# A change to a kernel

A Trainium2 kernel in raw Bass. Each change is traced through the code before it is run; then its result is given, and at the end why.

## The inputs

From the reference program:

~~~python
D_MODEL = 2048
BATCH = 1
SEQ = 256
DEPTH = 1
MIX_WIDTH = D_MODEL
POOL_WIDTH = MIX_WIDTH // 2
POOL_WINDOWS = (2, 4, 8, 16)
POOL_GROUP = POOL_WIDTH // len(POOL_WINDOWS)
ATTN_WIDTH = MIX_WIDTH - POOL_WIDTH
HEAD_DIM = 128
N_HEADS = ATTN_WIDTH // HEAD_DIM
DILATED_PATTERNS = ((128, 1), (512, 4), (2048, 16))
MAX_WINDOW = max(w for w, _ in DILATED_PATTERNS)
Q_BLOCK = 128
IN_WIDTH = POOL_WIDTH + 3 * ATTN_WIDTH
D_FF = 4 * D_MODEL
NORM_EPS = 1e-6
N_MEM = 256
D_MIX = D_MODEL
D_DELTA = D_MIX // 2
D_CONV = D_MIX - D_DELTA
DN_HEADS = 8
DN_HEAD_DIM = D_DELTA // DN_HEADS
DN_CONV_W = 4
DN_CHUNK = 64
CF_CONV_W = 31
XA_HEADS = 4
XA_HEAD_DIM = D_MODEL // XA_HEADS
D_FF_2 = 4 * D_MODEL
EPS = 1e-6
D_IN = 4 * D_DELTA + 2 * DN_HEADS + 2 * D_CONV
_drawn_inputs = setup_inputs
def setup_inputs(seed=0):
    out = dict(first_inputs(seed))
    for name, value in second_inputs(seed + 1).items():
        if name != "x":
            out[name + "_2"] = value
    return out
def setup_inputs(seed=0):
    import zlib
    import numpy as np
    out = dict(_drawn_inputs(seed))
    spreads = {}
    factors = {'norm_mix_g_2': 3.596,
     'dn_norm_g_2': 8.0,
     'cf_dw_b_2': 3.221,
     'cf_ln_g_2': 20.3,
     'cf_ln_b_2': 23.556,
     'norm_xa_g_2': 8.0,
     'norm_mem_g_2': 8.0,
     'norm_mlp_g_2': 12.62,
     'norm_final_g_2': 22.649}
    for name, (base, spread) in spreads.items():
        noise = np.random.default_rng([zlib.crc32(name.encode()), seed]).standard_normal(out[name].shape)
        drawn = base * np.exp(spread * noise) if base else spread * noise
        out[name] = __import__('jax').numpy.asarray(drawn.astype(out[name].dtype))
    for name, factor in factors.items():
        out[name] = (out[name] * factor).astype(out[name].dtype)
    return out
~~~

## The kernel

This version passes the check below. Parts that the changes do not touch are left out, as marked.

~~~python
from contextlib import ExitStack
import numpy as np
import concourse.bass as bass
from concourse import mybir
F32 = mybir.dt.float32
F32R = mybir.dt.float32r
ACT = mybir.ActivationFunctionType
ALU = mybir.AluOpType
AX_X = mybir.AxisListType.X
P = 128
T = 256
TT = T // P
# ... lines 13 to 18 left out
COLS = 1024
BANK = 512
STEP = 2
# ... lines 22 to 25 left out
HEADS = 8
HD = 128
CHUNK = 64
# ... lines 29 to 34 left out
XHD = D // XHEADS
# ... lines 36 to 38 left out
LEVELS = 6
# ... lines 40 to 68 left out
class Own:
    def __init__(self, eng, sem):
        self.eng, self.sem, self.n = eng, sem, 0
    def mark(self, ins):
        self.n += 1
        ins.then_inc(self.sem, 1)
    def wait(self):
        self.eng.wait_ge(self.sem, self.n)
def build(nc, x, mem, vectors, squares, alibi, pool_avg, w_in, pool_w, pool_scale, w_out, w_up, w_down,
          final_g, w_in2, a_log, dt_bias, w_out2, wq, wk, wv, wo, w1, w2, final_g2, out):
    ctx = ExitStack()
    with ctx:
# ... lines 81 to 93 left out
        SQ = at("squares", [P, 11, P], 112)
# ... lines 95 to 103 left out
        IDENT, TRI, SAME, NEGMASK, ONES = (SQ[:, n, :] for n in range(5))
# ... lines 105 to 170 left out
        LT = units_at("lower_t", 5)
        ATT = units_at("attn_t", 4)
        XT = units_at("inverse_t", 3)
        PAIRS = HEADS
        XP = at("inverse", [P, PAIRS, P], slot(0))
        XM = at("inverse_half", [P, PAIRS, P], slot(0) + 4)
        WL = at("level_product", [P, PAIRS, P], slot(7))
        XN = at("inverse_half_t", [P, PAIRS, P], slot(7) + 4)
        OFF_DIAGONAL = at("level_masks", [P, LEVELS - 2, P], slot(10) + 4)
# ... lines 180 to 224 left out
        ps = ctx.enter_context(nc.psum_tensor("ps", [P, 8, BANK], F32))
# ... lines 226 to 269 left out
        dve_own = sem("dve_own")
# ... lines 271 to 330 left out
        w_done = sem("w_done")
        wl_ready = sem("wl_ready")
        xw_done = sem("xw_done")
        inv_done = sem("inv_done")
        inv_a = sem("inv_a")
        inv_b = sem("inv_b")
# ... lines 337 to 482 left out
        def dw_vec(n, c):
            k = CONV * QK_TILES + n * HEADS + c
            return VEC[:, 1, k:k + 1]
        def dw_tap(j, c):
            k = j * HEADS + c
# ... lines 488 to 493 stand in the diff
            sp.dma_start(SQ[:, 0, :], squares[:, 0, :]).then_inc(gains_landed, 16)
            sp.dma_start(VEC_RAW[:, 0, :], vectors[0]).then_inc(gains_landed, 16)
            def load(s, src):
                if s >= NRAW:
# ... lines 498 to 504 left out
            def load_x(n, first, end):
                cols = slice(first * P, end * P)
                sp.dma_start(X[:, :, cols], x.rearrange("(t p) d -> p t d", p=P)[:, :, cols]).then_inc(x_landed[n], 16)
            def load_mlp(m, s0, p_m, h, up, down):
                rows = down.rearrange("(h s j p) n -> h s p j n", h=2, j=STEP, p=P)
                for half in range(2):
# ... lines 511 to 519 left out
                    for d in range(2):
                        for k in range(HK // STEP):
                            load(h0 + 4 * PS + d * (HK // STEP) + k, rows[half, k, :, :, d * COLS:(d + 1) * COLS])
# ... lines 523 to 552 left out
            sp.dma_start(OFF_DIAGONAL[:], squares[:, 11:, :]).then_inc(sq_landed, 16)
# ... lines 554 to 575 left out
        def _(pool):
# ... lines 577 to 585 left out
            def root(n, width, power=None, times=None):
                cols = slice(TT * n, TT * n + TT)
                power = halves[:, 0:TT] if power is None else power
                pool.wait_ge(sq_done, TT * (n + 1))
                own.mark(pool.tensor_scalar(ms[:, cols], ss[:, cols], 1.0 / width, EPS, ALU.mult, ALU.add))
                own.wait()
                pool.wait_ge(halves_ready, 2)
                last = pool.tensor_tensor(rstd[:, cols], ms[:, cols], power, ALU.pow)
                if times is not None:
                    own.mark(last)
                    own.wait()
                    last = pool.tensor_tensor(rstd[:, cols], rstd[:, cols], rstd[:, TT * times:TT * times + TT], ALU.mult)
# ... lines 598 to 626 left out
            own.mark(pool.tensor_scalar(l2[:], l2[:], EPS, None, ALU.add))
            own.wait()
            for n in range(2):
                own.mark(pool.tensor_tensor(l2r[:, n, :], l2[:, n, :], halves[:, 0:U16], ALU.pow))
# ... lines 631 to 666 left out
            for t in range(TT):
                col = slice(TT * N_F2 + t, TT * N_F2 + t + 1)
                part = ss_part[:, t:t + 1]
# ... lines 670 to 678 left out
        def _(pe):
            def gains_turn():
                pe.wait_ge(gains_landed, 32)
                pe.transpose(ps[:, 0, 0:P], VEC_RAW[:, 0, :], IDENT).then_inc(vec_turned, 1)
# ... lines 683 to 835 left out
            def turn_rows(src, group, done):
                for c in range(HEADS):
                    for t in range(TT):
                        last = pe.transpose(ps[:, 4 * group + c // 2, (c % 2) * T + t * P:(c % 2) * T + (t + 1) * P], src(c, t), IDENT)
# ... lines 840 to 845 left out
            def turn_probs(h):
# ... lines 847 to 850 left out
                pe.transpose(ps[:, 2 + s, 0:P], S1[:, s, 0:P], IDENT)
                pe.transpose(ps[:, 2 + s, P:T], S1[:, s, P:T], IDENT)
                pe.transpose(ps[:, 2 + s, T:NS], S1[:, s, T:NS], IDENT).then_inc(probs_turned, 1)
# ... lines 854 to 904 left out
            gemm_pass(S_OUT, P_OUT, during_out_a, H_OUT)
            gemm_pass(S_OUT + PS, P_OUT + 1)
            mlp(0, S_MLP, P_MLP, H_MLP)
            def turn_back(src, group, done):
                for t in range(TT):
# ... lines 910 to 918 stand in the diff
                    stationary(H_IN2)
                    pe.wait_ge(ba_split, 2)
                    for f in range(KT):
                        if f:
                            pe.matmul(ps[0:NBA, 4, 0:T], BAW[:, f, 0:NBA], HLO[:, f, :], start=False, stop=False)
# ... lines 924 to 927 left out
                elif (k, j) == (PS - 1, 0):
                    pe.wait_ge(ba_columns, 1)
                    for t in range(TT):
                        last = pe.transpose(ps[:, 5, 2 * t * NBA:2 * (t + 1) * NBA], BAT[0:2 * NBA, t * P:(t + 1) * P], IDENT[0:2 * NBA, 0:2 * NBA])
                    last.then_inc(ba_turned, 1)
            def during_k(k, j):
                if (k, j) == (5, 0):
# ... lines 935 to 940 left out
                    for n in range(T // CHUNK):
                        r = CHUNK * (n % 2)
                        last = pe.matmul(ps[:, n % 2, 32 + n // 2 * HEADS:32 + (n // 2 + 1) * HEADS], ONES[r:r + CHUNK, :],
                                         gate[r:r + CHUNK, n // 2, :], start=True, stop=True)
                    last.then_inc(gate_summed, 1)
            def during_v(k, j):
                if (k, j) == (2, 0):
                    left(P_IN2 + 1)
                    pe.transpose(ps[0:U16, 4, 0:P], gcs[:].rearrange("p t h -> p (t h)"), IDENT).then_inc(rows_ready, 1)
            def during_z(k, j):
                if (k, j) == (1, 0):
                    left(P_IN2 + 2)
                    pe.wait_ge(silu_ready, 2)
                    turn_back(COUT, 0, conv_back)
            def during_ga(k, j):
# ... lines 956 to 962 stand in the diff
                if k == 2:
                    left(P_IN2 + 3)
                    pe.wait_ge(qn_ready, 1)
                    turn_rows(lambda h, t: QTOK[:, t, h * HD:(h + 1) * HD], 1, qk2_turned)
                elif k == 3:
# ... lines 968 to 982 left out
                        t, h = u // HEADS, u % HEADS
                        last = pe.matmul(ps[:, 4 + u // 4, (u % 4) * P:(u % 4 + 1) * P],
                                         KT2[:, h, t * P:(t + 1) * P], with_[:, h, t * P:(t + 1) * P], start=True, stop=True)
                    last.then_inc(gram_done, 1)
            def during_gb(k, j):
# ... lines 988 to 1003 stand in the diff
                if k == 4:
                    pe.wait_ge(ht_lo, KT * (H_MEM + 1))
                    pe.wait_ge(v_ready, 1)
                    for u in range(U16):
                        t, h = u // HEADS, u % HEADS
                        last = pe.matmul(ps[:, 4 + u // 4, (u % 4) * P:(u % 4 + 1) * P], XT[:, u, :], VTOK[:, t, h * HD:(h + 1) * HD], start=True, stop=True)
                    last.then_inc(uw_done, 1)
                elif k == 5:
                    pe.wait_ge(uw_ready, 1)
                    pe.wait_ge(kbg_ready, 1)
                    for h in range(HEADS):
                        for t in range(TT):
                            last = pe.matmul(ps[:, 4 + h // 2, (h % 2) * T + t * P:(h % 2) * T + (t + 1) * P],
                                             KBG[:, t, h, :], XT[:, t * HEADS + h, :], start=True, stop=True)
                    last.then_inc(uw_done, 1)
            def during_wk1(k, j):
# ... lines 1020 to 1022 left out
                t, r = n // 2, CHUNK * (n % 2)
                rows = slice(r, r + CHUNK)
                if k == 0:
                    return
                if k % 2 == 0:
# ... lines 1028 to 1031 left out
                    other = slice(CHUNK - r, P - r)
                    for h in range(HEADS):
                        tokens = slice(t * P + r, t * P + r + CHUNK)
                        pe.matmul(ps[rows, 4 + h // 4, (h % 4) * P:(h % 4 + 1) * P], WT[:, h, tokens], ST[:, h, :], start=True, stop=True)
                        last = pe.matmul(ps[other, 6 + h // 4, (h % 4) * P:(h % 4 + 1) * P], QT2[:, h, tokens], ST[:, h, :], start=True, stop=True)
                    last.then_inc(ws_done, 1)
                else:
# ... lines 1039 to 1044 left out
                    if n + 1 < T // CHUNK:
                        for h in range(HEADS):
                            last = pe.matmul(ps[:, 4 + h // 4, (h % 4) * P:(h % 4 + 1) * P], KTOK[rows, t, h * HD:(h + 1) * HD], U[rows, t, h, :], start=True, stop=True)
# ... lines 1048 to 1087 left out
            pe.wait_ge(inv_a, 2)
# ... lines 1089 to 1106 left out
            def xturn(h, b0):
                pe.wait_ge(xprobs, h + 1)
                for k in range(TT):
                    for q in range(TT):
                        last = pe.transpose(ps[:, b0 + 2 + h % 2, k * T + q * P:k * T + (q + 1) * P], PX[:, h % 2, q, k * P:(k + 1) * P], IDENT)
# ... lines 1112 to 1162 left out
        def _(act):
            own = Own(act, act_own)
            def split_next(s):
# ... lines 1166 to 1171 left out
                act.activation(WHI[:, s % NSPLIT], RAW[:, s % NRAW], ACT.Copy).then_inc(hi_ready, 1)
# ... lines 1173 to 1177 left out
            def split_tiles(h, g, first, end, group):
                for k in range(first, end):
                    act.wait_ge(turned, TURNED[h] + k // 2 + 1)
                    v = ps[:, 4 * group + (k % 8) // 2, (k % 2) * T:(k % 2 + 1) * T]
                    if g is None:
                        act.activation(HHI[:, k, :], v, ACT.Copy).then_inc(ht_hi, 1)
                    else:
                        act.activation(HHI[:, k, :], v, ACT.Copy, scale=gain(g(k))).then_inc(ht_hi, 1)
            def split_blocks(h, g0, half):
                wait_landed(act, (h, half))
                for m in range(KT // 2):
                    k = KT // 2 * half + m
                    act.activation(HHI[:, k, :].rearrange("p (j r) -> p j r", r=SIDE),
                                   blocks_of((h, half))[1][:, :, :, m, :].rearrange("p t i r -> p (t i) r"), ACT.Copy, scale=gain(g0 + k)).then_inc(ht_hi, 1)
            def left(s_end, p, t, dst, func=ACT.Copy, norm=None):
# ... lines 1193 to 1197 left out
                scale = 1.0
                if norm is not None:
                    act.wait_ge(rstd_ready, norm + 1)
                    scale = rstd_of(norm, t)
                act.activation(dst, ps[:, g:g + 2, :].rearrange("p b n -> p (b n)"), func, scale=scale).then_inc((out0, out1)[t], 1)
# ... lines 1203 to 1205 left out
            def mlp(m, s_m, p_m, norm, h, g_of):
                for half in range(2):
                    s0, p0, q0 = s_m + half * HALF_STEPS, p_m + half * HALF_PASSES, 8 * m + 4 * half
                    def hidden_hi(p):
                        act.wait_ge(hidden_squared, q0 + p + 1)
                        for t in range(TT):
                            act.activation(AHI[:, 8 * p:8 * p + 8, t * P:(t + 1) * P].rearrange("p m (i r) -> p m i r", r=SIDE),
                                           RS[:, t].rearrange("p i m r -> p m i r"), ACT.Copy).then_inc(at_hi, 1)
# ... lines 1214 to 1235 left out
            def turned_probs(h):
# ... lines 1237 to 1240 left out
                act.activation(PT1[:, s, :], ps[:, 2 + s, 0:NS], ACT.Copy).then_inc(pt_ready, 1)
# ... lines 1242 to 1247 left out
            act.activation(WHI[:, 0, 0], RAW[:, 0, 0], ACT.Copy).then_inc(first_hi, 1)
            act.wait_ge(raw_landed[0], 16)
            act.activation(WHI[:, 0, 1], RAW[:, 0, 1], ACT.Copy).then_inc(hi_ready, 1)
            split_tiles(H_IN, lambda k: G_IN + k, STEP, 2 * STEP, 1)
            for n in range(4):
                for k in range(PS):
# ... lines 1254 to 1264 left out
                    elif n in (1, 2) and k == 5:
                        wait_landed(act, ("aq", "ak")[n - 1])
                        act.activation((QT, KTT)[n - 1][:].rearrange("p h (j r) -> p h j r", r=SIDE),
                                       RS_U[:].rearrange("p t i m r -> p m (t i) r"), ACT.Copy).then_inc((qt_ready, kt_ready)[n - 1], 1)
# ... lines 1269 to 1283 left out
            for n in range(2):
                for k in range(PS):
                    if n > 0 or k >= AHEAD:
                        split_next(S_OUT + n * PS + k)
                    if (n, k) == (0, 2):
                        act.wait_ge(pooled, 1)
                        act.activation(DT[:].rearrange("p h t -> p (h t)"), ps[:, 4:8, :].rearrange("p b n -> p (b n)"), ACT.Copy).then_inc(pooled_ready, 1)
# ... lines 1291 to 1302 left out
            act.activation(BAW[:, :, 0:NBA], BARAW[:], ACT.Copy).then_inc(ba_split, 1)
            flat_low = ps[:, 0:4, :].rearrange("p b n -> p (b n)")
            flat_high = ps[:, 4:8, :].rearrange("p b n -> p (b n)")
            def conv_load(n):
# ... lines 1307 to 1310 left out
                act.activation(CIN[:, :, CONV - 1:].rearrange("p c (j r) -> p c j r", r=SIDE), RS[:].rearrange("p t i m r -> p m (t i) r"), ACT.Copy).then_inc(cin_ready, 1)
# ... lines 1312 to 1314 left out
            def back_store(n, dst):
                wait_landed(act, ("bq", None, "bv")[n])
                act.activation(dst[:, 0, :].rearrange("p (h i c) -> p h i c", h=HEADS, c=SIDE),
                               (RS_BQ, None, RS_BV)[n][:, :, 0].rearrange("p i h c -> p h i c"), ACT.Copy).then_inc(sec0, 1)
            def conv_store(dst, group):
                act.wait_ge(conv_back, 1)
                act.activation(dst[:, 0, :], ps[:, 4 * group:4 * group + 2, :].rearrange("p b n -> p (b n)"), ACT.Copy).then_inc(sec0, 1)
# ... lines 1322 to 1337 left out
            for k in range(PS):
# ... lines 1339 to 1341 left out
                elif k == 1:
# ... lines 1343 to 1347 left out
                    act.activation(sp_e[:], sp_e[:], ACT.Exp, scale=-1.0).then_inc(spe_ready, 1)
                elif k == 3:
                    conv_load(0)
                elif k == 5:
                    act.wait_ge(gate_summed, 1)
                    act.activation(egl[:].rearrange("p (t b) h -> p b t h", b=2), ps[:, 0:2, 32:48].rearrange("p b (t h) -> p b t h", h=HEADS), ACT.Exp)
                    act.activation(gcs[:].rearrange("p t h -> p (t h)"), ps[:, 0, 0:U16], ACT.Copy).then_inc(gcs_ready, 1)
# ... lines 1355 to 1361 left out
            for k in range(PS):
# ... lines 1363 to 1367 left out
                elif k in (4, 5):
                    if k == 4:
                        act.wait_ge(rows_ready, 1)
                        act.activation(GROWS[0:U16, :], ps[0:U16, 4, 0:P], ACT.Copy).then_inc(diag_ready, 1)
# ... lines 1372 to 1390 left out
            for k in range(PS):
# ... lines 1392 to 1395 left out
                if k in (2, 3, 4):
                    act.wait_ge(qk2_turned, k - 1)
                    dst = (QT2, KT2, KBT)[k - 2]
                    act.activation(dst[:].rearrange("p h t -> p (h t)"), flat_high, ACT.Copy).then_inc(qk2_ready, 1)
# ... lines 1400 to 1403 left out
                    act.activation(DEC[:], DEC[:], ACT.Exp).then_inc(decay_ready, 1)
            for k in range(PS):
                split_next(S_IN2 + 5 * PS + k)
                if k == 0:
                    left(S_IN2 + 5 * PS, P_IN2 + 4, 0, GA[:, 0, :], norm=N_IN2)
# ... lines 1409 to 1421 stand in the diff
                if k == 0:
                    left(S_KV, P_IN2 + 5, 0, GBT[:, 0, :], ACT.Sigmoid, N_IN2)
                    split_turned(H_MEM, lambda k: G_MEM + k, 0, 1)
                    left(S_KV, P_IN2 + 5, 1, GBT[:, 1, :], ACT.Sigmoid, N_IN2)
                elif k == 2:
                    split_turned(H_MEM, lambda k: G_MEM + k, 1, 1)
                elif k == 3:
                    wait_landed(act, "gl")
                    act.wait_ge(pad31_ready, 1)
                    act.activation(CIN31[:, :, DW - 1:].rearrange("p c (j r) -> p c j r", r=SIDE), RS_U[:].rearrange("p t i m r -> p m (t i) r"), ACT.Copy).then_inc(c31_in, 1)
                    act.wait_ge(c31_in, 1)
                    act.wait_ge(bke_ready, 1)
                    for t in range(TT):
                        for h in range(HEADS):
                            last = act.activation(KBG[:, t, h, :], KTOK[:, t, h * HD:(h + 1) * HD], ACT.Copy, scale=bke[:, t, h:h + 1])
                    last.then_inc(kbg_ready, 1)
                elif k == 4:
                    act.wait_ge(uw_done, 1)
                    act.activation(U[:].rearrange("p t h d -> p (t h d)"), flat_high, ACT.Copy).then_inc(uw_ready, 1)
                elif k == 5:
                    act.wait_ge(uw_done, 2)
                    act.activation(WT[:].rearrange("p h t -> p (h t)"), flat_high, ACT.Copy).then_inc(uw_ready, 1)
                elif k == 6:
                    act.wait_ge(kbg_ready, 1)
                    act.wait_ge(exps_ready, 1)
                    for t in range(TT):
                        for h in range(HEADS):
                            v = KTOK[:, t, h * HD:(h + 1) * HD]
                            last = act.activation(v, v, ACT.Copy, scale=kd[:, t, h:h + 1])
                    last.then_inc(kdec_ready, 1)
            for k in range(PS):
# ... lines 1453 to 1456 left out
                if k == 1:
                    act.wait_ge(state_done, 1)
                    act.activation(ST[:], ps[:, 4:6, :].rearrange("p b (h d) -> p (b h) d", d=HD), ACT.Copy).then_inc(state_ready, 1)
                elif k == 3:
                    act.wait_ge(attn_done, 1)
                    act.activation(O[0:CHUNK, 0], ps[0:CHUNK, 6:8, :].rearrange("p b (h d) -> p (b h) d", d=HD), ACT.Copy).then_inc(qs_ready, 1)
                elif k % 2 == 0 and k:
                    n = k // 2
                    t, rows = n // 2, slice(CHUNK * (n % 2), CHUNK * (n % 2) + CHUNK)
                    other = slice(CHUNK - rows.start, P - rows.start)
                    act.wait_ge(ws_done, n)
                    act.activation(O[rows, t], ps[other, 6:8, :].rearrange("p b (h d) -> p (b h) d", d=HD), ACT.Copy).then_inc(qs_ready, 1)
            for k in range(PS):
# ... lines 1470 to 1482 left out
                if k in (5, 6):
                    t = k - 5
                    for h in range(HEADS):
                        u = t * HEADS + h
                        last = act.activation(O[:, t, h, :], O[:, t, h, :], ACT.Copy, scale=orst[:, u:u + 1])
# ... lines 1488 to 1495 left out
            for k in range(PS):
# ... lines 1497 to 1503 left out
                elif k in (3, 4):
                    act.wait_ge(c_final, k - 2)
                    for c in range(4 * k - 12, 4 * k - 8):
                        act.activation(CS[:, c, :], COUT31[:, c, :], ACT.Silu, scale=dw_vec(1, c), bias=dw_vec(2, c)).then_inc(cs_ready, 1)
                        act.wait_ge(cs_ready, c + 1)
                        act.activation(HHI[:, HEADS + c, :], CS[:, c, :], ACT.Copy).then_inc(ht_hi, 1)
            for k in range(PS):
                split_next(S_OUT2 + PS + k)
                if k in (1, 3):
                    n = (k - 1) // 2
                    wait_landed(act, ("xk0", "xk1")[n])
                    act.activation(KXT[:, 8 * n:8 * n + 8, :].rearrange("p h (j r) -> p h j r", r=SIDE),
                                   (RS_XQ, RS_U)[n][:].rearrange("p t i m r -> p m (t i) r"), ACT.Copy).then_inc(kx_ready, 1)
                elif k == 6:
                    split_blocks(H_XQ, G_XQ, 0)
            def xprobs_of(h, b0):
# ... lines 1520 to 1523 left out
                for q in range(TT):
                    last = act.activation(PX[:, s, q, :], ps[:, b0 + s, q * T:(q + 1) * T], ACT.Exp, bias=nmax[:, s, q:q + 1],
                                          scale=float(XHD) ** -0.5, accum_out=den[:, h, q:q + 1])
                last.then_inc(xprobs, 1)
            def xturned_probs(h, b0):
# ... lines 1529 to 1532 left out
                act.activation(PXT[:, s].rearrange("p k t -> p (k t)"), ps[:, b0 + 2 + s, :], ACT.Copy).then_inc(xpt, 1)
            for n in range(2):
                for k in range(PS):
# ... lines 1536 to 1543 left out
                    elif (n, k) == (1, 2):
                        act.wait_ge(kx_turned, 1)
                        act.activation(QXT[:, 0:8, :].rearrange("p k t -> p (k t)"), flat_high, ACT.Copy).then_inc(kx_ready, 1)
# ... lines 1547 to 1556 left out
            act.activation(QXT[:, 8:16, :].rearrange("p k t -> p (k t)"), flat_low, ACT.Copy).then_inc(kx_ready, 1)
# ... lines 1558 to 1577 left out
            def scale_early(t, c):
# ... lines 1579 to 1581 left out
                act.activation(v, v, ACT.Copy, scale=rstd_of(N_F2, t)).then_inc(early_final, 1)
# ... lines 1583 to 1593 left out
        def _(dve):
            own = Own(dve, dve_own)
            def split_next(s):
# ... lines 1597 to 1600 left out
                dve.tensor_tensor(WLO[:, s % NRAW], RAW[:, s % NRAW], WHI[:, s % NSPLIT].bitcast(F32), ALU.subtract).then_inc(lo_ready, 1)
            def split_turned(h, g, half, group):
                split_tiles(h, g, KT // 2 * half, KT // 2 * (half + 1), group)
            def split_tiles(h, g, first, end, group):
                for k in range(first, end):
                    dve.wait_ge(ht_hi, KT * h + k // 2 * 2 + 2)
                    v = ps[:, 4 * group + (k % 8) // 2, (k % 2) * T:(k % 2 + 1) * T]
                    if g is None:
                        dve.tensor_tensor(HLO[:, k, :], v, HHI[:, k, :].bitcast(F32), ALU.subtract).then_inc(ht_lo, 1)
                    else:
                        dve.scalar_tensor_tensor(HLO[:, k, :], v, gain(g(k)), HHI[:, k, :].bitcast(F32), ALU.mult, ALU.subtract).then_inc(ht_lo, 1)
            def turn(name, rows, p):
                if name in RT_AFTER:
                    wait_landed(dve, RT_AFTER[name])
                for t, o in enumerate((out0, out1)):
                    dve.wait_ge(o, p + 1)
                    dve.transpose(blocks_of(name)[0][:, t, :].rearrange("p (g m r) -> p g m r", g=P // SIDE, r=SIDE),
                                  rows[:, t, :].rearrange("p (m g r) -> p g m r", g=P // SIDE, r=SIDE)).then_inc(blocks_turned, 1)
# ... lines 1619 to 1627 left out
            def split_blocks(h, g0, half):
                for m in range(KT // 2):
                    k = KT // 2 * half + m
                    dve.wait_ge(ht_hi, KT * h + k // 2 * 2 + 2)
                    dve.scalar_tensor_tensor(HLO[:, k, :].rearrange("p (j r) -> p j r", r=SIDE),
                                             blocks_of((h, half))[1][:, :, :, m, :].rearrange("p t i r -> p (t i) r"), gain(g0 + k),
                                             HHI[:, k, :].bitcast(F32).rearrange("p (j r) -> p j r", r=SIDE),
                                             ALU.mult, ALU.subtract).then_inc(ht_lo, 1)
# ... lines 1636 to 1643 left out
            def add_residual(s_end, p, c0):
                for t, o in enumerate((out0, out1)):
# ... lines 1646 to 1651 left out
                    dve.tensor_tensor(v, ps[:, g:g + 2, :].rearrange("p b n -> p (b n)"), v, ALU.add).then_inc(o, 1)
# ... lines 1653 to 1655 left out
            def add_scaled(s_end, p, c0, norm):
                dve.wait_ge(rstd_ready, norm + 1)
                for t, o in enumerate((out0, out1)):
# ... lines 1659 to 1664 left out
                    dve.scalar_tensor_tensor(v, ps[:, g:g + 2, :].rearrange("p b n -> p (b n)"), rstd_of(norm, t), v, ALU.mult, ALU.add).then_inc(o, 1)
# ... lines 1666 to 1668 left out
            def mlp(m, s_m, p_m, norm, h, g_of):
                for half in range(2):
# ... lines 1671 to 1686 left out
                    def hidden_lo(p):
                        for t in range(TT):
                            dve.wait_ge(at_hi, TT * (q0 + p) + t + 1)
                            tiles = slice(8 * p, 8 * p + 8), slice(t * P, (t + 1) * P)
                            dve.tensor_tensor(ALO[:, tiles[0], tiles[1]].rearrange("p m (i r) -> p m i r", r=SIDE),
                                              RS[:, t].rearrange("p i m r -> p m i r"),
                                              AHI[:, tiles[0], tiles[1]].bitcast(F32).rearrange("p m (i r) -> p m i r", r=SIDE), ALU.subtract).then_inc(at_lo, 1)
# ... lines 1694 to 1726 left out
            def biased(h):
# ... lines 1728 to 1737 left out
                own.mark(dve.tensor_reduce(nmax[:, s, 0:1], S1[:, s, 0:P], AX_X, ALU.max))
                own.mark(dve.tensor_reduce(nmax[:, s, 1:2], S1[:, s, P:NS], AX_X, ALU.max))
                own.wait()
                dve.tensor_scalar(nmax[:, s, :], nmax[:, s, :], -1.0, None, ALU.mult).then_inc(max_ready, 1)
            def weighted(h):
                s = h % 2
                dve.wait_ge(attended, h + 1)
                own.mark(dve.reciprocal(rden[:, s, :], den[:, h, :]))
# ... lines 1746 to 1749 left out
            def normalised(n, rows):
                dve.wait_ge(rstd_ready, n + 1)
                for t in range(TT):
                    last = dve.tensor_scalar(rows[:, t, :], rows[:, t, :], rstd_of(n, t), None, ALU.mult)
# ... lines 1754 to 1756 left out
            dve.tensor_tensor(WLO[:, 0, 0], RAW[:, 0, 0], WHI[:, 0, 0].bitcast(F32), ALU.subtract).then_inc(first_lo, 1)
            dve.wait_ge(hi_ready, 1)
            dve.tensor_tensor(WLO[:, 0, 1], RAW[:, 0, 1], WHI[:, 0, 1].bitcast(F32), ALU.subtract).then_inc(lo_ready, 1)
# ... lines 1760 to 1814 left out
            dve.tensor_tensor(BAW[:, :, NBA:], BARAW[:], BAW[:, :, 0:NBA].bitcast(F32), ALU.subtract).then_inc(ba_split, 1)
            low = ps[:, 0:4, :].rearrange("p b n -> p (b n)")
            high = ps[:, 4:8, :].rearrange("p b n -> p (b n)")
            def conv4_tap(n, j):
# ... lines 1819 to 1824 left out
                for c in range(HEADS):
# ... lines 1826 to 1828 left out
                    else:
                        if c == 0:
                            own.wait()
                        last = dve.scalar_tensor_tensor(COUT[:, c, :], src, weight, COUT[:, c, :], ALU.mult, ALU.add)
                    if j < CONV - 1:
                        own.mark(last)
                if j == CONV - 1:
                    last.then_inc(conv_done, 1)
            def conv31_taps(first, end):
                for j in range(first, end):
                    for c in range(HEADS):
                        src = CIN31[:, c, j:j + T]
                        if j == 0:
                            last = dve.tensor_scalar(COUT31[:, c, :], src, dw_tap(j, c), dw_vec(0, c), ALU.mult, ALU.add)
                        else:
                            if c == 0:
                                dve.wait_ge(c31_own, HEADS * j)
                            last = dve.scalar_tensor_tensor(COUT31[:, c, :], src, dw_tap(j, c), COUT31[:, c, :], ALU.mult, ALU.add)
# ... lines 1847 to 1862 left out
            def sum_squares(n):
                dve.wait_ge(l2_sq, n + 1)
                dve.tensor_reduce(l2[:, n, :], SQT[:].rearrange("p t h d -> p (t h) d"), AX_X, ALU.add).then_inc(l2_sum, 1)
            def softplus_gate():
                dve.wait_ge(spe_ready, 1)
                own.mark(dve.tensor_scalar(sp_z[:], sp_e[:], 2.0, None, ALU.add))
                own.wait()
                own.mark(dve.reciprocal(sp_z[:], sp_z[:]))
                own.wait()
                own.mark(dve.tensor_tensor(sp_z[:], sp_z[:], sp_e[:], ALU.mult))
                own.wait()
                own.mark(dve.tensor_tensor(sp_q[:], sp_z[:], sp_z[:], ALU.mult))
                own.wait()
                own.mark(dve.tensor_scalar(sp_p[:], sp_q[:], 1.0 / (2 * LOG_TERMS - 1), None, ALU.mult))
                for n in range(LOG_TERMS - 2, 0, -1):
                    own.wait()
                    own.mark(dve.scalar_tensor_tensor(sp_p[:], sp_p[:], 1.0 / (2 * n + 1), sp_q[:], ALU.add, ALU.mult))
                own.wait()
                own.mark(dve.scalar_tensor_tensor(sp_p[:], sp_p[:], 1.0, sp_z[:], ALU.add, ALU.mult))
                own.mark(dve.tensor_scalar(adt[:], adt[:], 0.0, None, ALU.max))
                own.wait()
                own.mark(dve.scalar_tensor_tensor(sp_p[:], sp_p[:], 2.0, adt[:], ALU.mult, ALU.add))
                own.wait()
# ... lines 1886 to 1893 stand in the diff
                return units.rearrange("p u c -> p (u c)")
            def halves_of(lv):
                return each_pair(SQ[:, 5 + lv, :])
            high_units = ps[:, 4:8, :].rearrange("p b (u c) -> p (b u) c", c=P)
            for k in range(AHEAD, PS):
# ... lines 1899 to 1908 left out
                elif k == 7:
                    dve.wait_ge(ba_turned, 1)
                    dve.wait_ge(rstd_ready, N_IN2 + 1)
                    for t in range(TT):
                        own.mark(dve.tensor_scalar(ba[:, t, :], ps[:, 5, (2 * t + 1) * NBA:2 * (t + 1) * NBA], rstd_of(N_IN2, t), None, ALU.mult))
                    own.wait()
                    for t in range(TT):
                        last = dve.scalar_tensor_tensor(ba[:, t, :], ps[:, 5, 2 * t * NBA:(2 * t + 1) * NBA], rstd_of(N_IN2, t), ba[:, t, :], ALU.mult, ALU.add)
                    last.then_inc(ba_out, 1)
            for k in range(PS):
                split_next(S_IN2 + PS + k)
                if k == 0:
# ... lines 1921 to 1923 left out
                    own.mark(dve.tensor_tensor(adt[:], ba[:, :, HEADS:NBA], dtb[:].unsqueeze(1).broadcast_to([P, TT, HEADS]), ALU.add))
# ... lines 1925 to 1929 left out
                elif 3 <= k < 3 + CONV:
                    if k == 6:
                        dve.wait_ge(gcs_ready, 1)
                        dve.tensor_tensor(kd[:].rearrange("p t h -> p (t h)"), ps[:, 0, 16:16 + U16], gcs[:].rearrange("p t h -> p (t h)"), ALU.subtract).then_inc(kd_sub, 1)
# ... lines 1934 to 1965 left out
            for k in range(PS):
# ... lines 1967 to 1978 left out
                elif k == 4:
                    dve.wait_ge(gates_landed, 64)
                    own.mark(dve.tensor_tensor(DEC[:], DEC[:], gcs[:].rearrange("p t h -> p (t h)").unsqueeze(2).broadcast_to([P, U16, P]), ALU.subtract))
                elif k == 5:
# ... lines 1983 to 1986 left out
                    dve.tensor_tensor(DEC[:], DEC[:], NEGMASK.unsqueeze(1).broadcast_to([P, U16, P]), ALU.add).then_inc(decsub_ready, 1)
                elif k in (6, 7):
                    dve.wait_ge(gram_done, k - 5)
                    dve.wait_ge(decay_ready, 1)
                    dst = LT if k == 6 else ATT
                    dve.tensor_tensor(dst[:].rearrange("p u c -> p (u c)"), high, DEC[:].rearrange("p u c -> p (u c)"), ALU.mult).then_inc(gram_ready, 1)
# ... lines 1993 to 1999 stand in the diff
                xpt = XT[:, 0:PAIRS, :]
                if k == 0:
                    left(S_IN2 + 5 * PS, P_IN2 + 4, GA[:, 1, :], N_IN2)
                    own.wait()
                    own.mark(dve.tensor_tensor(xpt, eye, WL[:], ALU.subtract))
                elif k == 1:
                    own.wait()
                    dve.tensor_tensor(XM[:], XP[:], halves_of(1), ALU.mult).then_inc(xm_ready, 1)
                elif k <= LEVELS:
                    if k > 2:
                        own.mark(dve.transpose(flat(xpt), flat(XP[:])))
                        own.wait()
                        dve.tensor_tensor(XN[:], xpt, halves_of(k - 1), ALU.mult).then_inc(xn_ready, 1)
# ... lines 2013 to 2019 stand in the diff
                        own.mark(dve.tensor_tensor(XT[:, PAIRS:, :], XP[:], each_pair(TRI), ALU.mult))
                split_next(S_IN2 + 5 * PS + k)
                if k == 0:
                    own.wait()
                    own.mark(dve.transpose(flat(XP[:]), flat(xpt)))
                elif k == 1:
# ... lines 2026 to 2032 stand in the diff
                    dve.wait_ge(inv_done, 1)
# ... lines 2034 to 2040 stand in the diff
            for k in range(PS):
                split_next(S_KV + k)
                if k == 0:
                    split_turned(H_MEM, lambda k: G_MEM + k, 0, 1)
                    dve.wait_ge(out0, P_IN2 + 6)
# ... lines 2046 to 2056 left out
            for k in range(PS):
                split_next(S_KV + PS + k)
                n = k // 2
                t, r = n // 2, CHUNK * (n % 2)
                rows = slice(r, r + CHUNK)
                if k == 0:
                    dve.wait_ge(uw_ready, 1)
                elif k % 2 == 0:
                    dve.wait_ge(ws_done, n)
                    dve.tensor_tensor(U[rows, t], U[rows, t], two(4)[rows], ALU.subtract).then_inc(vn_ready, 1)
                else:
                    if 1 <= n < T // CHUNK - 1:
                        dve.wait_ge(state_done, n + 1)
                        dve.wait_ge(sd_ready, n)
                        dve.tensor_tensor(ST[:], SD[:], two(4), ALU.add).then_inc(state_ready, 1)
                    if r:
                        seen = slice(CHUNK if t == 0 else 0, P)
                        dve.wait_ge(qs_ready, (1, 4)[t])
                        own.mark(dve.tensor_tensor(O[seen, t], O[seen, t], eg[seen, t, :].unsqueeze(2).broadcast_to([seen.stop - seen.start, HEADS, HD]), ALU.mult))
                        own.wait()
                        dve.wait_ge(attn_done, t + 1)
                        dve.tensor_tensor(O[seen, t], O[seen, t], two(6)[seen], ALU.add).then_inc(o_ready, 1)
# ... lines 2079 to 2091 left out
            for k in range(PS):
# ... lines 2093 to 2101 left out
                elif k == 1:
                    dve.wait_ge(c_summed, 1)
                    for n in range(2):
                        v = COUT31[:, 4 * n:4 * n + 4, :]
                        dve.scalar_tensor_tensor(v, ps[:, 0, 0:T].unsqueeze(1).broadcast_to([P, 4, T]), -1.0 / COLS, v,
                                                 ALU.mult, ALU.add).then_inc(c_centred, 1)
                elif k == 2:
                    dve.wait_ge(c_sq_summed, 1)
                    dve.tensor_scalar(LN_VAR[:], ps[:, 1:3, 0], 1.0 / COLS, EPS, ALU.mult, ALU.add).then_inc(c_var, 1)
                    dve.wait_ge(c_rstd, 1)
                    for t in range(TT):
                        last = dve.tensor_scalar(LN_DIAG[:, t, :], IDENT, LN_RSTD[:, t:t + 1], None, ALU.mult)
# ... lines 2114 to 2118 left out
                elif k in (3, 4):
                    for c in range(4 * k - 12, 4 * k - 8):
                        dve.wait_ge(ht_hi, KT * H_OUT2 + HEADS + c + 1)
                        dve.tensor_tensor(HLO[:, HEADS + c, :], CS[:, c, :], HHI[:, HEADS + c, :].bitcast(F32), ALU.subtract).then_inc(ht_lo, 1)
# ... lines 2123 to 2132 left out
            def xmaxima(h, b0):
# ... lines 2134 to 2137 left out
                own.mark(dve.tensor_reduce(nmax[:, s, :], ps[:, b0 + s, :].rearrange("p (q k) -> p q k", q=TT), AX_X, ALU.max))
                own.wait()
                dve.tensor_scalar(nmax[:, s, :], nmax[:, s, :], -float(XHD) ** -0.5, None, ALU.mult).then_inc(xmax, 1)
            def xweighted(h, b0):
                s = h % 2
                dve.wait_ge(xatt, h + 1)
                own.mark(dve.reciprocal(rden[:, s, :], den[:, h, :]))
# ... lines 2145 to 2186 left out
            def add_last(t, c):
                dve.wait_ge(last_done, 2 * t + c + 1)
                v = X[:, t, COLS + c * BANK:COLS + (c + 1) * BANK]
                dve.scalar_tensor_tensor(v, ps[:, 4 * GROUPS[-1] + 2 * t + c, :], rstd_of(N_MLP2, t), v, ALU.mult, ALU.add).then_inc(last_added, 1)
            def gain_last(t, c):
                dve.wait_ge(last_added, 2 * t + c + 1)
                cols = slice(COLS + c * BANK, COLS + (c + 1) * BANK)
                dve.tensor_tensor(LAST[:, t, c * BANK:(c + 1) * BANK], X[:, t, cols], GB[:, cols], ALU.mult).then_inc(gained, 1)
# ... lines 2195 to 2209 left out
def kernel(**inputs):
# ... lines 2211 to 2215 left out
    def rows(*names):
# ... lines 2217 to 2244 left out
~~~

## The check

Each version is built for the chip and then run in the instruction-level simulator with its race detector on. The run must end, and the outputs must be finite and agree with the reference within bounds. A version can fail by a data race, a semaphore race, a deadlock, NaN or inf, wrong values, a read of memory that it has not written, or a refusal by the build. The simulator fills memory that was never written with NaN and refuses most reads of bytes that still belong to an earlier tile.

## Change 1, to the kernel above

~~~diff
--- before.py
+++ after.py
@@ -488,6 +488,9 @@
             return VEC[:, 2 + k // 124, k % 124:k % 124 + 1]
         def blocks(w):
             return w.rearrange("(s j p) n -> s p j n", j=STEP, p=P)
+        def by_bank(units):
+            return units.rearrange("p (b u) c -> p b u c", u=2)
+        w_units, xw_units = (ps[:, 4:8, 2 * P * n:2 * P * (n + 1)].rearrange("p b (u c) -> p b u c", c=P) for n in range(2))
         block = ctx.enter_context(nc.Block())
         @block.sync
         def _(sp):
@@ -910,9 +913,13 @@
                     for c in range(HEADS):
                         last = pe.transpose(ps[:, 4 * group + 2 * t + c // 4, (c % 4) * P:(c % 4 + 1) * P], src[:, c, t * P:(t + 1) * P], IDENT)
                 last.then_inc(done, 1)
-            def pairs(lhs, rhs, bank):
-                for h in range(PAIRS):
-                    last = pe.matmul(ps[:, bank + h // 4, (h % 4) * P:(h % 4 + 1) * P], lhs[:, h, :], rhs[:, h, :], start=True, stop=True)
+            def pairs(lhs, rhs, part):
+                for n in range(PAIRS):
+                    for r in (0, CHUNK):
+                        h = (n + r // 16) % PAIRS
+                        own = slice(r, r + CHUNK)
+                        c = 2 * P * part + h % 2 * P + r
+                        last = pe.matmul(ps[own, 4 + h // 2, c:c + CHUNK], lhs[own, h, own], rhs[own, h, own], start=True, stop=True)
                 return last
             def during_q(k, j):
                 if (k, j) == (PS - 2, 0):
@@ -956,7 +963,7 @@
                 if (k, j) == (7, 1):
                     pe.wait_ge(gram_ready, 2)
                     for h in range(HEADS):
-                        last = pe.transpose(ps[:, 4 + h // 4, (h % 4) * P:(h % 4 + 1) * P], LT[:, HEADS + h, :], IDENT)
+                        last = pe.transpose(ps[:, 4 + h // 2, (h % 2) * P:(h % 2 + 1) * P], LT[:, HEADS + h, :], IDENT)
                     last.then_inc(lp_turned, 1)
                 if j:
                     return
@@ -988,16 +995,16 @@
                 if 2 <= k <= LEVELS:
                     if j == 0:
                         pe.wait_ge(xm_ready, k - 1)
-                        pairs(LT, XM, 4).then_inc(w_done, 1)
+                        pairs(LT, XM, 0).then_inc(w_done, 1)
                     elif k < LEVELS:
                         pe.wait_ge(wl_ready, k - 1)
                         pe.wait_ge(xn_ready, k - 1)
-                        pairs(XN, WL, 6).then_inc(xw_done, 1)
+                        pairs(XN, WL, 1).then_inc(xw_done, 1)
                     else:
                         pe.wait_ge(inv_a, 1)
                         pe.wait_ge(xn_ready, k - 1)
-                        pairs(WL, XN, 4)
-                        pairs(XN, WL, 6).then_inc(inv_done, 1)
+                        pairs(WL, XN, 0)
+                        pairs(XN, WL, 1).then_inc(inv_done, 1)
             def during_wk0(k, j):
                 if j:
                     return
@@ -1409,13 +1416,12 @@
                 elif k == LEVELS:
                     act.wait_ge(w_done, k - 1)
                     act.wait_ge(xw_done, k - 2)
-                    act.activation(WL[:], ps[:, 4:6, :].rearrange("p b (u c) -> p (b u) c", c=P), ACT.Copy).then_inc(inv_a, 1)
+                    act.activation(by_bank(WL[:]), w_units, ACT.Copy).then_inc(inv_a, 1)
                     act.wait_ge(inv_done, 1)
                     act.wait_ge(inv_b, 1)
                     for r in (0, CHUNK):
                         rows, cols = slice(r, r + SIDE), slice(r + SIDE, r + CHUNK)
-                        last = act.activation(XT[rows, 0:PAIRS, cols], ps[rows, 4:6, :].rearrange("p b (u c) -> p (b u) c", c=P)[:, :, cols],
-                                              ACT.Copy, scale=-1.0)
+                        last = act.activation(by_bank(XT[rows, 0:PAIRS, cols]), w_units[rows, :, :, cols], ACT.Copy, scale=-1.0)
                     last.then_inc(inv_a, 1)
             for k in range(PS):
                 split_next(S_KV + k)
@@ -1886,8 +1892,6 @@
                 dve.wait_ge(ea_ready, 1)
                 dve.scalar_tensor_tensor(gate[:], sp_p[:], -1.0, alog[:].unsqueeze(1).broadcast_to([P, TT, HEADS]), ALU.mult, ALU.mult).then_inc(gate_ready, 1)
             eye = IDENT.unsqueeze(1).broadcast_to([P, PAIRS, P])
-            w_units = ps[:, 4:6, :].rearrange("p b (u c) -> p (b u) c", c=P)
-            xw_units = ps[:, 6:8, :].rearrange("p b (u c) -> p (b u) c", c=P)
             def each_pair(m):
                 return m.unsqueeze(1).broadcast_to([P, PAIRS, P])
             def flat(units):
@@ -1993,7 +1997,7 @@
                     if k == 7:
                         dve.wait_ge(lp_turned, 1)
                         dve.wait_ge(gram_ready, 1)
-                        own.mark(dve.tensor_tensor(LT[:, 0:PAIRS, :], LT[:, 0:PAIRS, :], w_units, ALU.add))
+                        own.mark(dve.tensor_tensor(by_bank(LT[:, 0:PAIRS, :]), by_bank(LT[:, 0:PAIRS, :]), w_units, ALU.add))
                         own.wait()
                         own.mark(dve.tensor_tensor(WL[:], LT[:, 0:PAIRS, :], each_pair(SQ[:, 5, :]), ALU.mult))
             for k in range(PS):
@@ -2013,7 +2017,7 @@
                     if k < LEVELS:
                         dve.wait_ge(w_done, k - 1)
                         dve.wait_ge(sq_landed, 32)
-                        dve.tensor_tensor(WL[:], w_units, each_pair(OFF_DIAGONAL[:, k - 2, :]), ALU.mult).then_inc(wl_ready, 1)
+                        dve.tensor_tensor(by_bank(WL[:]), w_units, by_bank(each_pair(OFF_DIAGONAL[:, k - 2, :])), ALU.mult).then_inc(wl_ready, 1)
                     else:
                         dve.wait_ge(xn_ready, k - 1)
                         dve.tensor_tensor(xpt, xpt, each_pair(TRI), ALU.mult).then_inc(inv_b, 1)
@@ -2026,7 +2030,7 @@
                     dve.tensor_tensor(XN[:], xpt, halves_of(1), ALU.mult).then_inc(xn_ready, 1)
                 elif k < LEVELS:
                     dve.wait_ge(xw_done, k - 1)
-                    own.mark(dve.tensor_tensor(XP[:], XP[:], xw_units, ALU.subtract))
+                    own.mark(dve.tensor_tensor(by_bank(XP[:]), by_bank(XP[:]), xw_units, ALU.subtract))
                     own.wait()
                     dve.tensor_tensor(XM[:], XP[:], halves_of(k), ALU.mult).then_inc(xm_ready, 1)
                 elif k == LEVELS:
@@ -2034,7 +2038,7 @@
                     own.wait()
                     for r in (0, CHUNK):
                         rows, cols = slice(r, r + SIDE), slice(r + SIDE, r + CHUNK)
-                        last = dve.tensor_scalar(XT[rows, PAIRS:, cols], xw_units[rows, :, cols], -1.0, None, ALU.mult)
+                        last = dve.tensor_scalar(by_bank(XT[rows, PAIRS:, cols]), xw_units[rows, :, :, cols], -1.0, None, ALU.mult)
                     last.then_inc(inv_b, 1)
                 else:
                     dve.tensor_tensor(heads(VTOK), heads(VTOK), per_head(beta[:]), ALU.mult).then_inc(v_ready, 1)
~~~

### Trace

1. The hunks, in order.
- Setup: `by_bank` splits a unit axis 4 x 2. `w_units` and `xw_units` become views of PSUM banks 4 to 7, columns 0:256 and 256:512.
- `pairs`: third argument is now a half `part`. Each head is two 64x64 matmuls at partitions 0 and 64, into bank 4 + h//2.
- `during_ga`: the eight LT transposes go to banks 4 to 7, columns 0:256 (formerly banks 4 and 5).
- `during_gb`: calls pass 0 and 1 instead of 4 and 6; semaphores `w_done`, `xw_done`, `inv_done` are unchanged.
- ACT at `k == LEVELS`: WL copy and the final XT copy read the new `w_units`.
- DVE definitions: the old views (banks 4-5 and 6-7) are removed.
- DVE: the LT add, the WL mask, the XP subtraction and the final XT write use the new views. No wait is added or removed.

2. Indices of `pairs`. At n=0, r=0 gives h=0, bank 4; r=64 gives h=4, bank 6. At n=3: h=3, bank 5, and h=7, bank 7. At n=4: h=4, bank 6, and h=0, bank 4. At n=7: h=7, bank 7, and h=3, bank 5. Column start is 256*part + (h%2)*128 + r, largest 256+128+64 = 448, end 512. Every head is covered for both r. The local name `own` is a slice inside `pairs` only.

3. Do two row tiles write one bank together? The Trainium skill's PSUM page forbids different row tiles in one bank at the same time. Neighbours sit two banks apart. Bank 6 is written by r=64 at n=0,1 and by r=0 at n=4,5, with several matmuls between. Across the two back-to-back calls at k=6, the first ends with banks 7 and 5 and the second starts with 4 and 6; bank 4 was last written by r=64 at n=1..., which needs a correction in the next step.

4. Correction: r=64 writes bank 4 for h=0,1, at n=4,5. From n=5 (r=64, bank 4) to the next call's n=0 (r=0, bank 4), the four matmuls of n=6,7 intervene. These are 64-column matmuls; the Trainium skill gives matmuls starting and completing in program order with short starts apart, and no exact guard. This is a small residual doubt, not a printed fault. Operand starts 0 and 64 for lhsT, rhs and output are legal tile positions.

5. What about blocks that are no longer written, rows 0:64 x columns 64:128 and the mirror? Part 0 holds the LT transposes there, over columns 0:256 of all four banks. Part 1 holds earlier full-bank gram products: `ps[:, 4 + u // 4, (u % 4) * P:(u % 4 + 1) * P]` for u = 0..15 fills banks 4 to 7. So the stale bytes are written and finite.

6. Do stale values reach a result? `WL = w_units * OFF_DIAGONAL` relies on a level mask, whose pairs lie inside blocks of up to 32. `XP -= xw_units` now adds garbage to cross-chunk blocks of XP. XM and XN are masked by `halves_of`, and `pairs` reads only `[own, h, own]`. DVE transpose works in 32x32 blocks and keeps or swaps content only within such blocks, as `flat` gives. At the end `XT[:, PAIRS:] = XP * TRI` and `xpt * TRI`. TRI's content is not printed. Its use for a cumulative sum that is subtracted from the chunk total suggests a within-chunk triangle, which zeroes the cross-chunk blocks. On that reading the values hold.

7. Unmasked WL copy at k=6: ACT copies the whole `w_units`, garbage included. The consumers are `pairs(WL, XN, 0)` and `pairs(XN, WL, 1)`, reading diagonal 64 blocks only. The final reads take rows r:r+32, columns r+32:r+64, which lie in a written block. This closes.

8. Is the earlier contraction over 128 equal to 64? XM, XN and the masked WL are zero across chunks, and the removed output blocks are masked. The product inside each diagonal block is unchanged.

9. Shapes. `by_bank(each_pair(...))` splits a zero-stride axis, giving [P,4,2,P]. The PSUM view has strides 512, 128, 1; u and c merge. The partial-column reads have three free dims, as do existing activations such as `"p t i m r -> p m (t i) r"`. Each DVE op has one PSUM tensor input. No refusal is visible.

10. LT transposes into banks 6 and 7: PE waits `gram_ready` 2, which DVE raises after its second read of `high`. DVE then waits `lp_turned` before reading. Ordered.

11. Sharing of banks in the levels, k=2. PE waits `xm_ready` 1, writes part 0, raises `w_done` 1. DVE waits it, reads banks 4-7, raises `wl_ready` 1. PE at j=1 waits `wl_ready` 1 before writing part 1, raises `xw_done` 1. DVE reads, marks and waits on its own semaphore, then raises `xm_ready` 2. PE at k=3 waits 2 before writing. At k=5 the counts are `xm_ready` 4, `wl_ready` 4, `xw_done` 4. PE and DVE never overlap in these banks.

12. Level k=6, first half: PE waits `xm_ready` 5, writes part 0, `w_done` reaches 5. ACT waits `w_done` 5 and `xw_done` 4 and copies WL. Could DVE still be reading part 1? XM for `xm_ready` 5 follows `own.wait()` on the k=5 subtraction, and `w_done` 5 depends on it. DVE's work at that time, `xpt * TRI` and `XP * TRI` included, is in SBUF. No clash. PE waits `inv_a` 1 before overwriting part 0. Closed.

13. Level k=6, final reads. PE raises `inv_done` to 1 after both calls. ACT: `act.wait_ge(inv_done, 1)`, `act.wait_ge(inv_b, 1)`, then for r=0 reads `w_units[0:32, :, :, 32:64]` in banks 4,5,6,7, then rows 64:96. DVE: `dve.wait_ge(inv_done, 1)`, `own.wait()`, then `xw_units[0:32, :, :, 32:64]`, the same four banks, then rows 64:96. Does anything order them?

14. `inv_b` gets its first increment from `xpt * TRI`, issued by DVE before it reaches its final reads. ACT's wait for 1 is met by it; the value 2 comes only after DVE's PSUM reads and ACT does not ask for it. DVE does not wait for `inv_a` 2. Its `own` semaphore counts only DVE instructions. Both engines are released by the same `inv_done` and go to the same quadrant of banks 4 to 7. Formerly ACT had banks 4-5 and DVE 6-7, so these waits were enough.

15. Is a read against a read harmful? The Trainium skill's PSUM page says ScalarE-read with VectorE-read on one bank and quadrant raises `PSUM_COLLISION`, even at disjoint columns, and that readers get wrong data. The kernel elsewhere avoids this: DVE `split_tiles` waits `ht_hi` at `k // 2 * 2 + 2`, so ACT is finished with both tiles of a bank first. Nothing closes the suspicion here.

16. Later consumers: `v_ready` on DVE follows the final reads, and uw matmuls come after; ACT's XT completion has the `inv_a` 2 wait, though part of that region is left out. No second fault is established.

17. Weighing: values survive if TRI is chunk-local, and no count is left unmet, so no deadlock. The first fault is the unordered ACT and DVE access to banks 4 to 7 after `inv_done`, met on any schedule since no semaphore separates them. The forecast is a PSUM bank conflict.

Verdict before the run: it fails with a data race (chance of passing: 8 in 100).

### Result

The version failed with a data race.

~~~text
PsumBankConflict: PSUM bank conflict (core 0): DVE READ(ps) and the earlier Activation READ(ps) both use PSUM bank 4, partitions 0-31, and nothing orders them: the earlier instruction is Activation instruction #384 and engine DVE is only synchronized with Activation instructions through #383.
Prior Instruction I-15312 : ACT Activation wait:S[inv_b]>=1 out=[dt.float32@inverse_t_120_set+32:[[2048, 32], [128, 8], [1, 32]]] in=[dt.float32@ps_set+2080:[[4096, 32], [512, 4], [128, 2], [1, 32]], 0, -1, 0] func=ActivationFunctionType.Copy 
Current Instruction I-17467 : DVE TensorScalarPtr wait:S[dve_own]>=144 out=[dt.float32@inverse_t_120_set+1056:[[2048, 32], [128, 8], [1, 32]]] in=[dt.float32@ps_set+2336:[[4096, 32], [512, 4], [128, 2], [1, 32]], -1] op0=AluOpType.mult reverse0=False op1=AluOpType.bypass reverse1=False apply_transpose=False is_tensor_scalar_addr=False is_scalar_tensor_tensor=False is_tensor_tensor_scan=False negate_second_output=False 
~~~

## Trying a fix

Steps 13 and 14 found it. ACT instruction #384, waiting only `inv_b` >= 1, reads bank 4, partitions 0-31. The DVE read, waiting `dve_own` >= 144, is ordered after ACT only through #383. ACT must await DVE's second `inv_b` increment, making `inv_a` 2 cover both readers.

~~~diff
--- before.py
+++ after.py
@@ -1419,5 +1419,5 @@
                     act.activation(by_bank(WL[:]), w_units, ACT.Copy).then_inc(inv_a, 1)
                     act.wait_ge(inv_done, 1)
-                    act.wait_ge(inv_b, 1)
+                    act.wait_ge(inv_b, 2)
                     for r in (0, CHUNK):
                         rows, cols = slice(r, r + SIDE), slice(r + SIDE, r + CHUNK)
~~~

DVE raises `inv_b` to 2 on the last of its in-order `xw_units` reads, so ACT starts after them. DVE's path to that increment needs `inv_done` and nothing that ACT issues later, so no cycle appears. PE's printed wait for `inv_a` 2 then covers both readers before banks 4 to 7 are reused. Remaining risks are a `TRI` that is not chunk-local, which would let stale cross-chunk blocks into `XT`, and left-out lines. Chance of passing: 84 in 100.

The patched version passed the check.

The run confirms that the order is enough and nothing deadlocks; the patched version was not run on a chip. "waiting only `inv_b` >= 1" is inexact: ACT also waits for `inv_done` >= 1. The new count cures the fault but gives up the overlap of the two final reads. Placing the last two products in banks 4-5 and 6-7, with both reads changed to match, should keep that overlap. With the present order of `pairs` it would put r=64 at n=3 and r=0 at n=4, two row tiles, next to each other in one bank.

## Why change 1 failed

The deciding rule is in the message and in the Trainium skill's PSUM page: two engines may not use one bank and 32-partition quadrant at once, two reads at different columns included. The page measured an error status and wrong data in the readers, so a chip would be harmed whenever the reads overlap in time.

Before the change the same waits sufficed, because ACT read `ps[rows, 4:6, :]` and DVE read banks 6-7.

The trace in hindsight. The verdict was right, by the right cause: steps 13 to 15 decided it, with the four shared banks, the early `inv_b` increment and the read-against-read rule.

Step 3 is false in "Neighbours sit two banks apart": r=64 at n=3 writes bank 7 and r=0 at n=4 writes bank 6, one apart; n=1 to n=2 goes from 6 to 5. No neighbours share a bank. Step 3's slip on bank 4 was corrected in step 4.

Steps 6 and 8 rested on guesses about `TRI` and the masks, whose contents are not printed. The patched version's pass supports them on the check's inputs, since it keeps the smaller products at every level. Step 4's row-tile doubt on a chip stays open.

To carry over. When PSUM results are re-laid so that two products share banks, check every pair of accesses by two different engines, reads and writes alike, for a common bank and quadrant, even at disjoint columns. Each such pair needs an order between the two accesses; check which increment each wait really accepts.
